# A change to a kernel

A Trainium2 kernel in raw Bass. Each change is traced through the code before it is run; then its result is given, and at the end why.

## The inputs

From the reference program:

~~~python
D_MODEL = 1024
BATCH = 1
SEQ = 256
DEPTH = 4
CTX_LEN = 256
GRID_W = 64
N_MIXERS = 3
WIDTH = D_MODEL
POOL_WINDOWS = (2, 4, 8, 16)
N_POOL_GROUPS = 4
POOL_GROUP = WIDTH // N_POOL_GROUPS
HEAD_DIM = 64
N_HEADS = WIDTH // HEAD_DIM
WIN_ROWS_MAX = 8
WIN_COLS = 16
CONV_WIDTH = 3
EPS = 1e-6
N_POOL_LAYERS = (DEPTH + 2) // 3
N_NA_LAYERS = (DEPTH + 1) // 3
N_CONV_LAYERS = DEPTH // 3
DEPTH_2 = 2
CHUNK = 64
D_HEAD = 64
QBLOCK = 128
ROPE_THETA = 10000.0
A_HEADS = 4
A_DV = 2 * D_HEAD
B_HEADS = 8
B_LOOKBACK = 8
B_BAND = (B_LOOKBACK + 1) * CHUNK
B_MAX_REL = 256
B_REL_SIZE = CHUNK + B_MAX_REL
C_HEADS = 4
C_DV = 2 * D_HEAD
N_BRANCH = 3
D_FF = 2816
A_QK = A_HEADS * 2 * D_HEAD
A_V = A_HEADS * A_DV
B_QKV = B_HEADS * D_HEAD
C_QK = C_HEADS * D_HEAD
C_V = C_HEADS * C_DV
SPLITS = (A_QK, A_QK, A_V, B_QKV, B_QKV, B_QKV, C_QK, C_QK, C_V, C_V, N_BRANCH * D_MODEL)
IN_COLS = sum(SPLITS)
_drawn_inputs = setup_inputs
def setup_inputs(seed=0):
    out = dict(first_inputs(seed))
    for name, value in second_inputs(seed + 1).items():
        if name != "x":
            out[name + "_2"] = value
    return out
def setup_inputs(seed=0):
    import zlib
    import numpy as np
    out = dict(_drawn_inputs(seed))
    spreads = {}
    factors = {'norm_g': 2.746,
     'na_rpb': 8.0,
     'conv_db': 8.0,
     'ffn1_norm_2': 3.905,
     'a_q_norm_2': 7.157,
     'a_k_norm_2': 6.998,
     'a_lambda_k1_2': 3.426,
     'a_subln_2': 13.165,
     'b_q_norm_2': 8.0,
     'b_k_norm_2': 8.0,
     'c_out_norm_2': 6.845,
     'ffn2_norm_2': 3.981,
     'b_rel_bias_2': 3.465}
    for name, (base, spread) in spreads.items():
        noise = np.random.default_rng([zlib.crc32(name.encode()), seed]).standard_normal(out[name].shape)
        drawn = base * np.exp(spread * noise) if base else spread * noise
        out[name] = __import__('jax').numpy.asarray(drawn.astype(out[name].dtype))
    for name, factor in factors.items():
        out[name] = (out[name] * factor).astype(out[name].dtype)
    return out
~~~

## The kernel

This version passes the check below. Parts that the changes do not touch are left out, as marked.

~~~python
from contextlib import ExitStack
import concourse.bass as bass
from concourse import mybir
F32 = mybir.dt.float32
F32R = mybir.dt.float32r
ALU = mybir.AluOpType
ACT = mybir.ActivationFunctionType
AX = mybir.AxisListType
P = 128
D = 1024
SEQ = 256
NT = SEQ // P
KC = D // P
EPS = 1e-6
DEPTH = 4
HD = 64
# ... lines 17 to 21 left out
FF = 2816
FF_PAIRS, FF_REST = 5, 256
IN_COLS = 7680
# ... lines 25 to 33 left out
ADA_ORDER = (0, 2, 1, 3) + tuple(range(4, DEPTH * ADA_COLS))
# ... lines 35 to 37 left out
ADA_SUMMED = (4, 6, 8) + tuple(range(10, DEPTH * ADA_COLS))
def ada_sent(stage, g):
    places = ADA_AT.get(stage, {})
    return [a for at, a in places.items()
            if min(at + (4 if any(at - 6 < p < at for p in places) else 2), GN[stage] - 1) == g]
C_COND, C_FFN1, C_MIX, C_FFN2, C_PSCALE, C_DW, C_DB, C_ADAB, C_NORMG = 0, 16, 32, 48, 64, 80, 104, 112, 208
NCOL = 240
# ... lines 45 to 50 stand in the diff
NA_ROW = 7680
NA_ORDER = (0, 4, 5, 2, 3, 1, 6, 7)
NA_EARLY, NA_LATE = (0, 1), (2, 3)
NA_TURN_BANK = (6, 7, 3, 3)
NA_UNITS = 16
NA_Z_BANK = (3, 5, 6, 7)
# ... lines 57 to 89 left out
    def one(self, what):
        self.n += 1
        self.marks[self.name, what] = self.n
        return 1
    def count(self, what):
        return self.marks.get((self.name, what), 1)
def on(base, step, i):
    return base if i is None else i * step + base
def free(ap, dims, at=0):
    return bass.AP(ap.tensor, ap.offset + at, [list(ap.ap[0])] + [list(d) for d in dims])
def program(nc, I, out, marks):
    na_rows = nc.dram_tensor("na_rows", (GRID_W, NA_ROW), F32, kind="Internal").ap()
    rel_rows = nc.dram_tensor("rel_rows", (LAYERS, P, REL_PITCH), F32, kind="Internal").ap()
    with ExitStack() as ctx:
# ... lines 104 to 110 left out
        act_rows = sb("act_rows", [P, 2 * KC + 24, SEQ])
        full = sb("full", [P, 2048])
        x_res = sb("x_res", [P, NT, D])
        proj = sb("proj", [P, NT * IN_COLS])
# ... lines 115 to 132 left out
        act_rows_r = nc.alloc_sbuf_tensor_at("act_rows_r", [P, 2 * KC + 24, SEQ], F32R, offset=nc.lookup_mloc(act_rows).addr)
        xt_hi, xt_lo = ([act_rows_r[:, (2 * s + low) * KC:(2 * s + low + 1) * KC, :] for s in range(2)] for low in range(2))
        qt, qk_hi = act_rows[:, 2 * KC:2 * KC + 24, :], act_rows_r[:, 2 * KC:2 * KC + 24, :]
# ... lines 136 to 143 left out
        group_used = sem("group_used")
        acc_free = [sem("acc_free0"), sem("acc_free1")]
# ... lines 146 to 153 left out
        pe_done, act_done, dve_done = sem("pe_done"), sem("act_done"), sem("dve_done")
        pe_s, act_s, dve_s, part_s = (Signal(x, n, marks) for x, n in ((pe_done, "pe"), (act_done, "act"), (dve_done, "dve"), (ada_part, "part")))
        def reads(b, i=None):
            return on(b // 2 + 2, 1, i)
# ... lines 158 to 165 left out
        def ada_sum(a, c, dims, at=0):
# ... lines 167 to 171 left out
        def qk_lo_at(chunk):
            base, width = ((0, NA_COLS), (D, NA_COLS), (NA_CTX, 2048))[chunk // 8]
# ... lines 174 to 177 left out
        def qk_lo_pair(k):
            o, width = qk_lo_at(2 * k)
# ... lines 180 to 191 left out
        def na_rows_of(u, dims, at=0):
            where, o = ((full, 0), (full, 1024), (proj, CTX_RES))[u % 3]
            return free(where[:, 0:1], dims, o + at)
        def mix_rows_of(i, dims, c=0, at=0):
            return free(full[:, 0:1], dims, (i % 2) * 768 + c * 384 + at)
# ... lines 197 to 208 left out
        def hidden_ready(engine, name, l, j):
            b = B0[f"{name}_in{l}"] + (2 * (j // 2) + 1 if j < 2 * FF_PAIRS else 2 * FF_PAIRS)
            engine.wait_ge(acc_free[b % 2], reads(b))
        def gate_bank(key, s, nb):
            return nb if key == "p3" else 4 + 2 * s + nb
        def pooled_bank(streams, k, s):
# ... lines 215 to 220 stand in the diff
            return free(proj[:, 0:1], [[1, n]], f // per * POOL_COLS + D + f % per * width)
        def both_streams(chunk, low=False):
            return free(act_rows_r[:, KC * low + chunk, 0:1], [[2 * KC * SEQ, 2], [1, SEQ]])
        def grouped(engine, name, f):
            if f in (3, 7):
                engine.wait_ge(group_used, G0[name + "_grp"] + f // 4 + 1)
            else:
                engine.wait_ge(pe_done, pe_s.count(("gp", name, f)))
        def sum_made(engine, stage, t, nb):
# ... lines 230 to 233 left out
        def x_made(engine, stage, t, nb):
            if t == 1:
                engine.wait_ge(acc_free[(B0[stage] + nb) % 2], reads(B0[stage] + nb))
            else:
                engine.wait_ge(dve_done, dve_s.count(("x", stage, t, nb)))
        def head_rope(m, half=None):
            at, n = ((0, HD) if half is None else (NT * HD + half * 32, 32))
            return free(qt[:, 0:1, 0:1], [[HD, NT], [0, 8], [1, n]], 20 * SEQ + m * 256 + at)
# ... lines 242 to 244 left out
        def decay_of(h):
            return pj((BK, MIX_DECAY)[h % 2], 384, IN_COLS, t=h // 2)
        def end_of(stage):
            return G0[stage] + GN[stage] - 1
        def pj(col, n, width, t=None, at=0, p0=0, p1=P):
            base = proj[p0:p1, 0:1]
            if t is None:
                return free(base, [[width, NT], [1, n]], at + col)
            return free(base, [[1, n]], at + t * width + col)
        block = ctx.enter_context(nc.Block())
        @block.sync
        def _(sp):
# ... lines 257 to 280 left out
            def narrow(w, blocks, nw, stage=None, prev=None, order=None):
                v = w.rearrange("(c p) n -> p c n", p=P)
                def groups(n0, n, i=None):
                    for j in range(n * 4):
                        b = on(n0 + j // 4, 2, i)
                        c = (j % 4) * 2
                        send(v[:, c:c + 2, bass.ds(b * nw, nw)], [[nw, 2], [1, nw]], i)
                if stage:
                    for g in range(4 * blocks):
                        b, c = order[g // 4] if order else g // 4, (g % 4) * 2
                        send(v[:, c:c + 2, b * nw:(b + 1) * nw], [[nw, 2], [1, nw]])
                        if stage == "p0_in" and g == 1:
                            sp.dma_start(free(proj[:, 0:1], [[D, NT], [1, D]], CTX_RES),
                                         I["ctx"].rearrange("a (t p) d -> p (a t) d", p=P)).then_inc(ctx_in, 16)
                            ada_weights(2)
                            ada_weights(3)
                        if g == 7 and prev:
                            for nb in range(2):
                                x_made(sp, prev, 1, nb)
                            if prev == "p0_out":
                                sp.wait_ge(scratch_in, 16)
                                load_bias(0)
                                load_bias(1)
                        for a in ada_sent(stage, g):
                            ada_weights(a)
                    return
                if blocks >= 4:
                    with sp.Fori(0, blocks // 2) as i:
                        groups(0, 2, i)
                    sent[0] += 8 * (blocks // 2 - 1)
                if blocks % 2:
                    groups(blocks - 1, 1)
# ... lines 313 to 326 left out
            def tables_of(l, part):
                if part == 0:
                    for k, name in enumerate(("a_q_norm_2", "a_k_norm_2")):
                        send_table(head_gain[:, k, :], bass.AP(I[name].tensor, l * HD, [[0, P], [1, HD]]))
                    for k, name in enumerate(("b_q_norm_2", "b_k_norm_2")):
                        for p in (0, HD):
                            send_table(mix_cols[p:p + HD, k:k + 1], bass.AP(I[name].tensor, l * HD, [[1, HD], [1, 1]]))
                if part == 1:
                    for h in range(4):
                        send_table(mix_cols[:, 2 + h:3 + h], bass.AP(I["c_out_norm_2"].tensor, l * 512 + h * P, [[1, P], [1, 1]]))
                    send_table(mix_cols[:, 6:7], bass.AP(I["a_subln_2"].tensor, l * 128, [[1, P], [1, 1]]))
# ... lines 338 to 341 left out
                if part == 2:
                    for k, name in enumerate(("a_lambda_q1_2", "a_lambda_k1_2", "a_lambda_q2_2", "a_lambda_k2_2")):
                        send_table(free(qt[:, 0:1, 0:1], [[1, HD]], 22 * SEQ + k * HD), bass.AP(I[name].tensor, l * HD, [[0, P], [1, HD]]))
                    send_table(free(bias[:, 0:1], [[SEQ, 8], [1, SEQ]], 1024), bass.AP(rel_rows.tensor, l * P * REL_PITCH + 128,
                                                                              [[REL_PITCH - 1, P], [REL_HEAD, 8], [1, SEQ]]))
            def keep_rel(l):
# ... lines 348 to 354 stand in the diff
                wide(I["pool_w_out"][j], 8)
            ada_weights(0)
            ada_weights(1, (0, 1))
            sp.wait_ge(param_in, 16 * PARAMS)
            ada_weights(1, (2, 3))
            pool_weights(0, "p0_in")
            narrow(I["na_w_in"][0], 8, 512, "na_in", "p0_out", NA_ORDER)
            for j in range(8):
# ... lines 363 to 365 left out
                send(I["na_w_out"][0][j * P:(j + 1) * P, :], [[1, D]])
                if j in (1, 3):
                    keep_rel(j // 2)
            narrow(I["conv_w_in"][0], 8, 512, "cv_in", "na_out", CV_ORDER)
            wide(I["conv_w_out"][0], 8)
            pool_weights(1, "p3_in", "cv_out")
            for l in range(LAYERS):
                def ffn_weights(gate, up, down, tables=False):
                    vg, vu = (w.rearrange("(c p) n -> p c n", p=P) for w in (gate, up))
                    for pair in range(FF_PAIRS):
                        for v in (vg, vu):
                            for c in range(0, KC, 2):
# ... lines 378 to 380 left out
                    for c in range(0, KC, 4):
# ... lines 382 to 384 left out
                ffn_weights(I["ffn1_w_gate_2"][l], I["ffn1_w_up_2"][l], I["ffn1_w_down_2"][l], tables=True)
# ... lines 386 to 402 left out
        def _(pool):
            def low(g, i=None):
                pool.wait_ge(hi_done, on(g + 1, 8, i))
                s = g % SLOTS
                pool.tensor_tensor(w_lo[:, s, :], raw[:, s, :], w_hi[:, s, :].bitcast(F32),
                                   ALU.subtract).then_inc(lo_done, 1)
            def masked(hp):
                pool.wait_ge(bias_in[hp % 2], 128 * (hp // 2 + 1))
                both = free(bias[:, 0:1], [[SEQ, 4], [1, SEQ]], (hp % 2) * 1024)
                pool.tensor_tensor(both, both, free(na_mask[:, 0:1], [[0, 4], [1, SEQ]]), ALU.add).then_inc(bias_masked, 1)
# ... lines 413 to 429 left out
        def _(act):
            parts = [0]
            def split(n, i=None):
                for _ in range(n):
# ... lines 434 to 438 left out
                    act.activation(w_hi[:, g % SLOTS, :], raw[:, g % SLOTS, :],
                                   ACT.Copy).then_inc(hi_done, 1)
# ... lines 441 to 452 left out
            act.activation(free(cond[:, 0:1, 0:1], [[1, 2], [32, KC]]), free(cols[:, 0:1], [[8, 2], [1, 8]], C_COND), ACT.Silu).then_inc(act_done, act_s.one("cond"))
# ... lines 454 to 474 left out
            def rows_normed(key, t):
                act.wait_ge(dve_done, dve_s.count(("rinv", key, t)))
                act.activation(pj(t * D, D, D, t=0), stream(t), ACT.Copy, scale=rstat[:, t:t + 1]).then_inc(act_done, act_s.one(("xn", key, t)))
# ... lines 478 to 480 left out
            def gained(key, t, u, l):
# ... lines 482 to 487 left out
                last.then_inc(act_done, act_s.one(("full", key, t, u)))
            def high_of_tile(key, t, prev=None, half=None, some=None, by_act=()):
                n = KC // units_of(t)
                for u in some or (range(units_of(t)) if half is None else units_of_half(t, half)):
                    if u in by_act:
                        act.wait_ge(act_done, act_s.count(("full", key, t, u)))
                    else:
                        act.wait_ge(dve_done, dve_s.count(("full", key, t, u)))
                    tile_free(prev, t)
                    act.activation(xt_hi[t // 2][:, u * n:(u + 1) * n, (t % 2) * P:(t % 2 + 1) * P],
                                   ps[:, turn_bank(key, t, u), 0:n * P].rearrange("p (c n) -> p c n", c=n),
                                   ACT.Copy).then_inc(act_done, act_s.one(("xhi", key, t, u)))
            def high_of_normed(key, t, prev, gain, unit=None):
                for u in range(4) if unit is None else (unit,):
# ... lines 502 to 506 left out
                    last.then_inc(act_done, act_s.one(("xhi", key, t, u)))
# ... lines 508 to 536 left out
                high_of_normed(key, 1, prev, gain)
            def gate_rows(key, s=0):
                for nb in range(2):
                    act.wait_ge(pe_done, pe_s.count(("gate", key, s, nb)))
                    o = s * 1024 + nb * 512
                    act.activation(pt[:, o:o + 512], ps[:, gate_bank(key, s, nb), :], ACT.Copy).then_inc(act_done, act_s.one(("gate", key, s, nb)))
# ... lines 543 to 548 stand in the diff
                        act.activation(xt_hi[s][:, 2 * k:2 * k + 2, :], ps[:, pooled_bank(streams, k, s), :].rearrange("p (c n) -> p c n", c=2),
                                       ACT.Copy).then_inc(act_done, act_s.one(("xhi", name + "d", s, k)))
                def gate_silu(n, q):
                    bk = 2 * ((b + n) % 2) + 4 * q
                    return act.activation(pool_gate(4 * (n - 2) + 2 * q, streams, 1024), ps[:, bk:bk + 2, :], ACT.Silu)
                def high_of_z(f):
                    act.wait_ge(dve_done, dve_s.count(("full", name + "z", f if streams > 1 else f | 1)))
# ... lines 556 to 558 left out
                    if streams > 1:
                        act.activation(both_streams(f), ps[:, bank, :].rearrange("p (s n) -> p s n", s=2), ACT.Copy,
                                       scale=scale).then_inc(act_done, act_s.one(("xhi", name + "z", f)))
                    else:
                        act.activation(xt_hi[0][:, f, :], ps[:, bank, f % 2 * SEQ:(f % 2 + 1) * SEQ], ACT.Copy,
                                       scale=scale).then_inc(act_done, act_s.one(("xhi", name + "z", f)))
                for n in range(3):
                    if streams == 1 and n == 0:
                        split(1)
                        load(free(bias[:, 0:1], [[1, 2048]]), I["bands"], table_in)
                        load(free(qt[:, 0:1, 0:1], [[1, D]]), bass.AP(I["final_g"].tensor, 0, [[0, P], [1, D]]), final_gain_in)
# ... lines 570 to 572 left out
                    if n == 2:
                        if streams > 1:
                            load(na_rows[:, 0:NA_HEADS * RPB_HEAD], bass.AP(I["na_rpb"].tensor, 0, [[0, GRID_W], [1, NA_HEADS * RPB_HEAD]]),
# ... lines 576 to 608 left out
            def na_high(k):
                act.wait_ge(pe_done, pe_s.count(("tp", "naq", 0, k)))
                act.activation(qk_hi[:, 2 * k:2 * k + 2, :], ps[:, NA_TURN_BANK[k], :].rearrange("p (c n) -> p c n", c=2),
                               ACT.Copy, scale=0.125).then_inc(act_done, act_s.one(("qk_hi", "na", k)))
            def na_keys_high(n):
                act.wait_ge(group_used, G0["na_in"] + 4 * n + 4)
                for hp in range(4 * n - 12, 4 * n - 8):
                    act.activation(keys_high(hp), ps[:, keys_bank(hp), :].rearrange("p (s n) -> p s n", s=2),
                                   ACT.Copy).then_inc(act_done, act_s.one(("keys", hp)))
            def na_z_high(k):
                act.wait_ge(dve_done, dve_s.count(("na_z", k)))
                act.wait_ge(group_used, end_of("na_in") + 1)
                act.activation(xt_hi[0][:, 2 * k:2 * k + 2, :], ps[:, NA_Z_BANK[k], :].rearrange("p (c n) -> p c n", c=2),
                               ACT.Copy).then_inc(act_done, act_s.one(("xhi", "naz", 0, k)))
# ... lines 623 to 627 left out
            def na_layer():
# ... lines 629 to 637 left out
                for i in range(NA_UNITS + 2):
                    if i < NA_UNITS:
# ... lines 640 to 642 left out
                        act.activation(na_rows_of(i, [[512, 2], [1, 256]], 256), ps[:, 4:6, 256:512],
                                       ACT.Copy).then_inc(act_done, act_s.one(("na_c", i)))
# ... lines 645 to 656 left out
                    if i >= 2:
# ... lines 658 to 661 left out
                        act.activation(pt[:, (u % 2) * 1024 + 512:(u % 2) * 1024 + 1024], ps[:, 7, :],
                                       ACT.Copy).then_inc(act_done, act_s.one(("na_pt", u, 1)))
# ... lines 664 to 671 left out
                act.wait_ge(acc_free[(B0["na_in"] + 7) % 2], reads(B0["na_in"] + 7))
# ... lines 673 to 682 left out
            def conv_layer():
                g, b = G0["cv_in"], B0["cv_in"]
                def high_of_p(k):
                    act.wait_ge(dve_done, dve_s.count(("full", "cvp", 0, k)))
                    act.activation(xt_hi[1][:, 2 * k:2 * k + 2, :], ps[:, CV_P_BANK[k], :].rearrange("p (c n) -> p c n", c=2),
                                   ACT.Copy).then_inc(act_done, act_s.one(("xhi", "cvp", 0, k)))
# ... lines 689 to 703 left out
            def ffn(name, l):
# ... lines 705 to 707 left out
                def pair(n, i=None, ahead=0):
                    split(4 - ahead, i)
                    act.wait_ge(group_used, on(g + 8 * n + 3 + 1, 8, i))
                    rows = pj(0, FF, FF)[:, :, bass.ds(on(n * 512, 512, i), 512)]
# ... lines 712 to 719 left out
                def high_of_hidden(j):
# ... lines 721 to 725 left out
                    act.activation(xt_hi[hidden_buffer(j)][:, 2 * (j % 4):2 * (j % 4) + 2, :], ps[:, 4 + j % 4, :].rearrange(
                        "p (c n) -> p c n", c=2), ACT.Copy).then_inc(act_done, act_s.one(("xhi", key, 0, j)))
# ... lines 728 to 749 left out
            def mix(l):
                stage = f"mix_in{l}"
                g, b = G0[stage], B0[stage]
                def pair_of(n):
                    return ps[:, 2 * ((b + n) % 2):2 * ((b + n) % 2) + 2, :]
# ... lines 755 to 932 left out
        def _(pe):
# ... lines 934 to 986 left out
            def first_block(stage, nw, key, tiles=(0, 1), turns={}):
# ... lines 988 to 990 left out
                for t in tiles:
                    x_made(pe, prev, t, 0)
                    for k in range(4):
# ... lines 994 to 1000 left out
                        if t < 2 or k % 2 == 0:
                            pe.wait_ge(dve_done, dve_s.count(("xt", key, t, k if t < 2 else k // 2)))
# ... lines 1003 to 1009 left out
            def one_block(b, g, nw, tiles, i=None, ada={}, after=None, ctx_key=None, between=None):
                pe.wait_ge(acc_free[(b - 2) % 2], reads(b - 2, i))
                for k in range(4):
                    s = weights(g + k, i)
                    if k in ada and ada[k] not in ADA_SUMMED:
                        modulation(b, ada)
                    for t in tiles:
                        if after is not None and k == (0 if len(tiles) > NT else 1) and t == tiles[-2]:
                            pe.wait_ge(ada_read, after + 1)
                        if ctx_key and k == 0 and t >= 2:
                            if t == 2:
                                for held_bank in range(4, 8):
                                    read_out(held_bank)
                            pe.wait_ge(dve_done, dve_s.count(("xt", ctx_key, t, 1)))
                        for c in range(2):
                            last = mm3(ps[:, bank_of(b, t), 0:nw], t, 2 * k + c, w_hi[:, s, c * nw:(c + 1) * nw],
                                       w_lo[:, s, c * nw:(c + 1) * nw], k == 0 and c == 0, k == 3 and c == 1)
                    last.then_inc(group_used, 1)
                    if k == 1 and between is not None:
                        between()
                if all(a in ADA_SUMMED for a in ada.values()):
                    totals(b, ada, len(tiles))
# ... lines 1032 to 1035 left out
            def modulation(b, ada):
                pe.wait_ge(acc_free[(b - 1) % 2], reads(b - 1))
# ... lines 1038 to 1041 left out
            def streams_product(o, weights_of, chunk, start, stop, streams):
                high, low = (both_streams(chunk), both_streams(chunk, True)) if streams > 1 else (xt_hi[0][:, chunk, :], xt_lo[0][:, chunk, :])
# ... lines 1044 to 1046 left out
            def feature_block(stage, n, streams, between={}):
                b, g, ada, before = B0[stage] + n, G0[stage] + 4 * n, ada_of(stage, n), max(ada_of(stage, n - 1).values(), default=None)
                pe.wait_ge(acc_free[b % 2], reads(b - 2))
                for k in range(4):
                    s = weights(g + k)
                    if k in ada and ada[k] not in ADA_SUMMED:
                        modulation(b, ada)
                    for j in range(4):
                        if before is not None and (k, j) == ((0, 2) if streams > 1 else (1, 0)):
                            pe.wait_ge(ada_read, before + 1)
                        o = ps[:, bank_of(b, j), :] if streams > 1 else ps[:, bank_of(b, j // 2), j % 2 * SEQ:(j % 2 + 1) * SEQ]
                        for c in range(2):
                            first = k == 0 and c == 0 and (streams > 1 or j % 2 == 0)
                            last = streams_product(o, lambda w: w[:, s, c * 512 + j * P:c * 512 + (j + 1) * P], 2 * k + c, first,
                                                   k == 3 and c == 1, streams)
                    last.then_inc(group_used, 1)
                    if k in between:
                        between[k]()
                if all(a in ADA_SUMMED for a in ada.values()):
                    totals(b, ada, 2 * streams)
# ... lines 1067 to 1069 left out
            def start():
                def part(t, k):
                    s = weights(k) if t == 0 else k
                    if t < 2 or k % 2 == 0:
                        pe.wait_ge(dve_done, dve_s.count(("xt", "p0", t, k if t < 2 else k // 2)))
# ... lines 1075 to 1108 left out
            def blocks(stage, n, nw, key, tiles=(0, 1)):
                g, b = G0[stage], B0[stage]
                ada = [ada_of(stage, j) for j in range(n)]
                after = [max(ada[j].values(), default=None) for j in range(n)]
                if stage == "p0_in":
                    start()
                else:
                    first_block(stage, nw, key, tiles)
# ... lines 1117 to 1123 stand in the diff
                            one_block(b + 2 + j, g + 8 + 4 * j, nw, tiles, i=i)
                else:
                    for j in range(2, n // 2 * 2):
                        one_block(b + j, g + 4 * j, nw, tiles, ada=ada[j], after=after[j - 1])
                if n % 2:
                    one_block(b + n - 1, g + 4 * (n - 1), nw, tiles)
            def last_chunks(stage, key, k0, k1, tiles, place, then, buf=None):
                g, b = G0[stage], B0[stage]
                turn_at = k0 + (1 if stage[0] in "fm" else 2)
                for t in tiles:
                    for nb in range(2):
                        for k in range(k0, k1):
# ... lines 1136 to 1142 left out
                            if t == tiles[0] and nb == 0:
                                pe.wait_ge(lo_done, g + k + 1)
                                if k % 2 == 0:
                                    pe.wait_ge(dve_done, dve_s.count(("xt", key, 0, k // 2)))
# ... lines 1147 to 1170 left out
            def pool_layer(name, l, streams):
# ... lines 1172 to 1175 left out
                def pooled(k):
                    for s in range(streams):
                        bank = pooled_bank(streams, k, s)
                        read_out(bank)
                        for c in range(2):
                            for t in range(NT):
                                lo, hi = ((0, P + POOL_REACH), (P - POOL_REACH, SEQ))[t]
                                last = pe.matmul(ps[:, bank, c * SEQ + lo:c * SEQ + hi],
                                                 pj((2 * k + c) * P, P, POOL_COLS, t=t, at=s * 2 * POOL_COLS),
                                                 free(bias[:, 0:1], [[1, hi - lo]], k * 512 + t * SEQ + lo), start=t == 0, stop=t == 1,
                                                 skip_group_check=True)
                        last.then_inc(pe_done, pe_s.one(("tp", name + "d", s, k)))
                        held[bank] = (dve_s, ("xt", name + "d", s, k))
                def first_pooled():
                    pe.wait_ge(acc_free[bi % 2], reads(bi + 2))
                    if streams > 1:
                        pe.wait_ge(const_in, 64)
# ... lines 1193 to 1212 stand in the diff
                        if f == 0:
                            pe.wait_ge(ada_read, max(ADA_AT["p0_in"].values()) + 1)
                        if f == 2:
                            pe.wait_ge(act_done, act_s.count(("silu", name)))
                        read_out(bank)
# ... lines 1218 to 1229 left out
                    held[bank] = (dve_s, ("xt", name + "z", 0, k) if f % 2 else ("xte", name, f))
                go, bo = G0[name + "_out"], B0[name + "_out"]
                pe.wait_ge(acc_free[(bi + 1) % 2], reads(bi + 3))
                for bank in range(4):
                    read_out(bank)
                def out_group(k, some):
                    s = weights(go + k) if some[0] == 0 else (go + k) % SLOTS
                    if some[0] == 0:
                        pe.wait_ge(dve_done, dve_s.count(("xt", name + "z", 0, k // 2) if k % 2 else ("xte", name, k)))
# ... lines 1239 to 1256 left out
            def na_scores(u):
# ... lines 1258 to 1260 left out
                for part, kc in ((0, key_chunk(hp)), (1, key_chunk(hp) + 4)):
                    for term in range(3):
                        for c in range(2):
                            rows = slice(c * HD, (c + 1) * HD)
# ... lines 1265 to 1293 left out
            def na_layer():
# ... lines 1295 to 1308 left out
                pe.wait_ge(acc_free[(b + 3) % 2], reads(b + 3))
# ... lines 1310 to 1317 left out
                def out_group(k):
                    if k == 0:
                        for n in (6, 7):
                            pe.wait_ge(acc_free[(b + n) % 2], reads(b + n))
# ... lines 1322 to 1325 left out
                    if k % 2 == 0:
                        pe.wait_ge(dve_done, dve_s.count(("xt", "naz", 0, k // 2)))
# ... lines 1328 to 1337 left out
                def gate_part(i):
                    n, k, t = 6 + i // 8, (i // 2) % 4, i % 2
                    if i % 8 == 0:
                        pe.wait_ge(acc_free[(b + 4 + 2 * (n - 6)) % 2], reads(b + 4 + 2 * (n - 6)))
# ... lines 1342 to 1344 left out
                for i in range(NA_UNITS + 2):
                    if i < NA_UNITS:
                        if i == 0:
                            pe.wait_ge(acc_free[(b + 4) % 2], reads(b + 4))
# ... lines 1349 to 1364 left out
                    if 1 <= i <= len(NA_LATE):
                        if i == 1:
                            pe.wait_ge(acc_free[(b + 5) % 2], reads(b + 5))
# ... lines 1368 to 1376 left out
            def conv_layer():
# ... lines 1378 to 1390 left out
                pe.wait_ge(acc_free[(b + 6) % 2], reads(b + 6))
                for k in range(4):
                    s = weights(go + k)
                    if k % 2 == 0:
                        pe.wait_ge(dve_done, dve_s.count(("xt", "cvp", 0, k // 2)))
                    for nb in range(2):
                        if k == 0 and nb == 1:
                            pe.wait_ge(acc_free[(b + 7) % 2], reads(b + 7))
# ... lines 1399 to 1445 left out
            def mix(l):
# ... lines 1447 to 1465 left out
                def scores(i):
                    for k in {0: range(4), 4: range(4, 8), 8: (8, 9)}.get(i, ()):
                        reader = act_s if k < 4 else dve_s
                        pe.wait_ge(reader.sem, reader.count(("qt", l, k)))
# ... lines 1470 to 1477 left out
                    for o, still, moving in parts:
                        for c in range(2):
                            rows = slice(c * HD, (c + 1) * HD)
# ... lines 1481 to 1537 left out
                def branch_group(j, k):
                    s = weights(gb + 2 * j + k)
                    _, _, hi, lo = MIX_Y[j % 3]
                    for t in range(NT):
                        o, at = ps[:, 4 + 2 * (j % 2) + t, :], slice(t * P, (t + 1) * P)
                        for c in range(2):
                            f = 2 * k + c
                            w, low = w_hi[:, s, c * 512:(c + 1) * 512], w_lo[:, s, c * 512:(c + 1) * 512]
# ... lines 1546 to 1601 left out
        def _(dve):
# ... lines 1603 to 1613 left out
            def ada_block(a, bank):
                n, to = conditions(a), 4 * ADA_ORDER[a]
# ... lines 1616 to 1623 left out
                dve.tensor_tensor(mods[:, to:to + 4, 0:n], free(ps[:, bank, 0:1], [[32, 4], [1, n]], P),
                                  free(cols[:, 0:1], [[1, 4], [0, n]], C_ADAB + to), ALU.add).then_inc(ada_read, 1)
            def ada_summed(a, bank, between=None):
# ... lines 1627 to 1629 left out
                for c in range(n):
                    for m in range(KC):
# ... lines 1632 to 1643 left out
                        else:
                            to = acc if m < KC - 1 else ada_sum(a, c, [[1, 512]])
# ... lines 1646 to 1652 left out
            def ada_sums(stage, n, tiles, between=None):
                b, some = B0[stage] + n, list(ada_of(stage, n).values())
                if some:
                    dve.wait_ge(acc_free[(b - 1) % 2], reads(b - 1))
# ... lines 1657 to 1670 left out
            def layer_gains(l):
                dve.wait_ge(ada_read, ADA_COLS * l + 4)
                for c in range(2 if l < 2 else 1):
                    dve.scalar_tensor_tensor(
                        out=gains[:, l, c, :], in0=mods[:, 24 * l + 8:24 * l + 16, c], scalar=1.0,
                        in1=cols[:, C_NORMG + 8 * l:C_NORMG + 8 * l + 8], op0=ALU.add, op1=ALU.mult).then_inc(dve_done, dve_s.one(("gains", l, c)))
                dve.wait_ge(dve_done, dve_s.count(("gains", l, 1 if l < 2 else 0)))
            def first_gains(half):
                dve.wait_ge(ada_read, 2 * half + 2)
                at = 4 * half
                for c in range(2):
                    dve.scalar_tensor_tensor(
                        out=gains[:, 0, c, at:at + 4], in0=mods[:, 8 + at:12 + at, c], scalar=1.0, in1=cols[:, C_NORMG + at:C_NORMG + at + 4],
                        op0=ALU.add, op1=ALU.mult).then_inc(dve_done, dve_s.one(("first_gains", half, c)))
# ... lines 1685 to 1695 left out
            def sum_of_squares(key, t):
                dve.wait_ge(act_done, act_s.count(("ss", key, t, 0)))
                dve.tensor_scalar(stat[:, 8 + t:9 + t], stat[:, 2 * t:2 * t + 1], 1.0 / D, EPS, ALU.mult,
                                  ALU.add).then_inc(dve_done, dve_s.one(("ssb", key, t)))
            def scaled_tile(key, t, scale, shift, half=None):
                n = KC // units_of(t)
                some = range(units_of(t)) if half is None else units_of_half(t, half)
                for u in some:
# ... lines 1704 to 1707 left out
                    last.then_inc(dve_done, dve_s.one(("full", key, t, u)))
# ... lines 1709 to 1711 left out
            def full_units(key, t, units, scale, shift):
                n = KC // units_of(t)
                for u in units:
# ... lines 1715 to 1718 left out
                    last.then_inc(dve_done, dve_s.one(("full", key, t, u)))
            def low_of_tile(key, t, u, n):
                dve.wait_ge(act_done, act_s.count(("xhi", key, t, u)))
                at = (slice(None), slice(u * n, (u + 1) * n), slice((t % 2) * P, (t % 2 + 1) * P))
                dve.tensor_tensor(xt_lo[t // 2][at], ps[:, turn_bank(key, t, u), 0:n * P].rearrange("p (c n) -> p c n", c=n),
                                  xt_hi[t // 2][at].bitcast(F32), ALU.subtract).then_inc(dve_done, dve_s.one(("xt", key, t, u)))
            def low_of_normed(key, t, gain, unit=None):
                for u in range(4) if unit is None else (unit,):
                    dve.wait_ge(act_done, act_s.count(("xhi", key, t, u)))
# ... lines 1728 to 1732 left out
                    last.then_inc(dve_done, dve_s.one(("xt", key, t, u)))
            def modulated(l):
                return (lambda s, f: gains[:, l, s, f:f + 1]), (lambda s, f: mods[:, 24 * l + f, s:s + 1])
            def low_of_qk(key, k, scale=0.125):
                dve.wait_ge(act_done, act_s.count(("qk_hi", key, k)))
                dve.scalar_tensor_tensor(out=qk_lo_pair(k), in0=ps[:, NA_TURN_BANK[k], :].rearrange("p (c n) -> p c n", c=2),
                                         scalar=scale, in1=qk_hi[:, 2 * k:2 * k + 2, :].bitcast(F32), op0=ALU.mult,
                                         op1=ALU.subtract).then_inc(dve_done, dve_s.one(("qk_lo", key, k)))
            def pair_of(b, s=0):
                k = 4 * s + 2 * (b % 2)
                return ps[:, k:k + 2, :]
# ... lines 1744 to 1790 left out
            def after_half(key, prev, factor, gain):
# ... lines 1792 to 1795 left out
                half_sum(prev, 1, 0, factor)
                low_of_normed(key, 0, gain)
                half_sum(prev, 1, 1, factor)
                sum_of_squares(key, 1)
                x_made(dve, prev, 1, 1)
                normed(key, 1)
# ... lines 1802 to 1808 stand in the diff
                                          xt_hi[s][:, 2 * k:2 * k + 2, :].bitcast(F32), ALU.subtract).then_inc(dve_done, dve_s.one(("xt", name + "d", s, k)))
                def z_made(f):
                    grouped(dve, name, f)
                    dve.wait_ge(acc_free[(b + f // 4) % 2], reads(b + 2 + f // 4))
                    bank = pool_features(f, streams)
                    v = ps[:, bank, :]
                    dve.tensor_tensor(v, v, pool_gate(f if streams > 1 else f - 1, streams), ALU.mult).then_inc(dve_done, dve_s.one(("full", name + "z", f)))
                def z_low(f):
                    dve.wait_ge(act_done, act_s.count(("xhi", name + "z", f if streams > 1 else f | 1)))
                    bank = pool_features(f, streams)
                    scale = cols[:, C_PSCALE + 8 * j + f:C_PSCALE + 8 * j + f + 1]
                    if streams > 1:
                        last = dve.scalar_tensor_tensor(out=both_streams(f, True), in0=ps[:, bank, :].rearrange("p (s n) -> p s n", s=2), scalar=scale,
                                                        in1=both_streams(f).bitcast(F32), op0=ALU.mult, op1=ALU.subtract)
                    else:
                        last = dve.scalar_tensor_tensor(out=xt_lo[0][:, f, :], in0=ps[:, bank, f % 2 * SEQ:(f % 2 + 1) * SEQ], scalar=scale,
                                                        in1=xt_hi[0][:, f, :].bitcast(F32), op0=ALU.mult, op1=ALU.subtract)
# ... lines 1826 to 1836 stand in the diff
                    pooled_low(0)
                pooled_low(1)
                pooled_low(2)
                ada_turns(name + "_in", 3, 2 * streams)
                pooled_low(3)
                if streams > 1:
# ... lines 1843 to 1855 left out
            def na_layer():
                g, b = G0["na_in"], B0["na_in"]
                for n in range(6):
# ... lines 1859 to 1862 left out
                    if n in (3, 4):
                        for hp in range(4 * n - 12, 4 * n - 8):
                            dve.wait_ge(act_done, act_s.count(("keys", hp)))
                            last = dve.tensor_tensor(keys_low(hp), ps[:, keys_bank(hp), :].rearrange("p (s n) -> p s n", s=2),
                                                     keys_high(hp).bitcast(F32), ALU.subtract)
# ... lines 1868 to 1894 left out
                def gate_scaled(k):
                    n = 6 + k // 2
                    dve.wait_ge(acc_free[(b + n) % 2], reads(b + n))
# ... lines 1898 to 1905 left out
                def gated(k):
# ... lines 1907 to 1909 left out
                    dve.tensor_tensor(z, z, pj(k * SEQ, SEQ, NA_COLS), ALU.mult).then_inc(dve_done, dve_s.one(("na_z", k)))
                def z_low(k):
                    dve.wait_ge(act_done, act_s.count(("xhi", "naz", 0, k)))
                    dve.tensor_tensor(xt_lo[0][:, 2 * k:2 * k + 2, :], ps[:, NA_Z_BANK[k], :].rearrange("p (c n) -> p c n", c=2),
                                      xt_hi[0][:, 2 * k:2 * k + 2, :].bitcast(F32), ALU.subtract)\
                       .then_inc(dve_done, dve_s.one(("xt", "naz", 0, k)))
                for i in range(NA_UNITS + 2):
                    if i < NA_UNITS:
# ... lines 1918 to 1922 left out
                        dve.tensor_tensor(na_rows_of(i, [[512, 2], [1, SEQ]]), ps[:, 4:6, 0:SEQ],
                                          free(bias[:, 0:1], [[512, 2], [1, SEQ]], ((i // 2) % 2) * 1024 + (i % 2) * SEQ),
                                          ALU.add).then_inc(dve_done, dve_s.one(("na_l", i)))
# ... lines 1926 to 1952 left out
            def conv_layer():
# ... lines 1954 to 1956 left out
                def copied(n):
                    dve.wait_ge(group_used, g + 4 * n + 3 + 1)
                    dve.tensor_copy(rows_of(n), pair_of(b + n)).then_inc(acc_free[(b + n) % 2], 1)
                def z_made(n):
                    dve.wait_ge(group_used, g + 4 * n + 3 + 1)
                    dve.wait_ge(acc_free[(b + n - 1) % 2], reads(b + n - 1))
                    dve.tensor_tensor(rows_of(n - 1), rows_of(n - 1), pair_of(b + n), ALU.mult).then_inc(acc_free[(b + n) % 2], 1)
                def z_turned(h, some):
                    dve.wait_ge(acc_free[(b + 2 * h + 1) % 2], reads(b + 2 * h + 1))
# ... lines 1966 to 1986 left out
                def p_made(h):
                    for n in (4 + 2 * h, 5 + 2 * h):
                        dve.wait_ge(acc_free[(b + n) % 2], reads(b + n))
                    a = rows_of(4 + 2 * h)
                    dve.tensor_tensor(a, a, rows_of(5 + 2 * h), ALU.mult).then_inc(dve_done, dve_s.one(("cv_p", h)))
                def times_conv(k):
                    dve.wait_ge(pe_done, pe_s.count(("tp", "cvp", 0, k)))
                    v = ps[:, CV_P_BANK[k], :]
                    dve.tensor_tensor(v, v, free(proj[:, 0:1], [[1, 512]], CONV_Y + k * 512), ALU.mult)                       .then_inc(dve_done, dve_s.one(("full", "cvp", 0, k)))
                def low_of_p(k):
                    dve.wait_ge(act_done, act_s.count(("xhi", "cvp", 0, k)))
                    dve.tensor_tensor(xt_lo[1][:, 2 * k:2 * k + 2, :], ps[:, CV_P_BANK[k], :].rearrange("p (c n) -> p c n", c=2),
                                      xt_hi[1][:, 2 * k:2 * k + 2, :].bitcast(F32), ALU.subtract)                       .then_inc(dve_done, dve_s.one(("xt", "cvp", 0, k)))
                dve.memset(free(proj[:, 0:1], [[ZT_ROW, 8], [1, 1]], ZT), 0.0)
                dve.memset(free(proj[:, 0:1], [[ZT_ROW, 8], [1, 1]], ZT + SEQ + 1), 0.0).then_inc(dve_done, dve_s.one("cv_pad"))
# ... lines 2002 to 2029 left out
            def ffn(name, l):
# ... lines 2031 to 2041 left out
                def turned(k):
# ... lines 2043 to 2047 left out
                    for i in range(4):
                        for q in range(4):
                            rows = free(proj[32 * i:32 * i + 32, 0:1], [[P, n], [FF, NT], [1, 32]], 4 * k * P + 32 * q)
                            to = free(ps[32 * q:32 * q + 32, 4 + 2 * (k % 2), 0:1], [[SEQ, n], [P, NT], [1, 32]], 32 * i)
# ... lines 2052 to 2135 left out
                dve.tensor_tensor(k, k, head_rstd(0), ALU.mult).then_inc(dve_done, dve_s.one(("rows", l, 0)))
# ... lines 2137 to 2448 left out
~~~

## The check

Each version is built for the chip and then run in the instruction-level simulator with its race detector on. The run must end, and the outputs must be finite and agree with the reference within bounds. A version can fail by a data race, a semaphore race, a deadlock, NaN or inf, wrong values, a read of memory that it has not written, or a refusal by the build. The simulator fills memory that was never written with NaN and refuses most reads of bytes that still belong to an earlier tile. The race detector takes semaphore waits and drains, with what follows from them, as order. Queue order serves between TensorE's matmuls and transposes, except in the row-tile case below; on another engine it does not order a compute instruction's write after an earlier compute instruction's read, whatever the distance. It also counts as data races, when nothing orders them, two engines on one PSUM bank and 32-partition quadrant, reads included; two matmuls from different row tiles of one tiling mode into one bank and quadrant; and two Pool instructions in which different Q7 cores both read or both write the same 16 partitions, the cores being counted from each operand's start partition. A wait on an engine's compute instruction covers its earlier compute instructions. Most reads of SBUF or PSUM bytes last written under another tensor's name are refused, padding included.

## Change 1, to the kernel above

~~~diff
--- before.py
+++ after.py
@@ -45,6 +45,7 @@
 AQ, AK, AV, BQ, BK, BV, CQ, CK, CV, CG, GATES = 0, 512, 1024, 1536, 2048, 2560, 3072, 3328, 3584, 4096, 4608
 NA_COLS, NA_CTX, CTX_RES = 4096, 8192, 12288
 POOL_COLS = 2048
+POOL_ORDER = (1, 0, 2, 3)
 POOL_WINDOWS = (2, 4, 8, 16)
 POOL_REACH = max(POOL_WINDOWS) // 2
 ZT, ZT_ROW, CONV_Y = 8192, SEQ + 2, 8192 + 8 * (SEQ + 2)
@@ -215,6 +216,13 @@
             return s if streams > 1 else (4, 6, 5, 7)[k]
         def pool_features(f, streams):
             return 4 + f % 4 if streams > 1 else pooled_bank(1, f // 2, 0)
+        def pool_rows(where, streams, c0, n, t0, width):
+            at = {"h": 8, "two": 16, "four": 4}[where]
+            return free(qt[:, 0:1, 0:1], [[SEQ, n * streams], [1, width]], (at + c0 * streams) * SEQ + t0)
+        def pooled_rows(k, streams):
+            return pool_rows("four" if k else "two", streams, 0, 2, 0, SEQ)
+        def pooled_out(k, streams, low=False):
+            return free(act_rows_r[:, KC * low + 2 * k, 0:1], [[SEQ, 2], [2 * KC * SEQ, streams], [1, SEQ]])
         def pool_gate(f, streams, n=512):
             width = SEQ * streams
             per = 1024 // width
@@ -348,7 +356,7 @@
                 for o, n in ((0, REL_ROW), (REL_ROW, REL_PITCH - REL_ROW)):
                     sp.dma_start(rel_rows[l, :, o:o + n], bass.AP(I["rel"].tensor, l * REL_ROW, [[0, P], [1, n]])).then_inc(rel_in, 16)
             def pool_weights(j, stage, prev=None):
-                narrow(I["pool_w_in"][j], 4, 512, stage, prev)
+                narrow(I["pool_w_in"][j], 4, 512, stage, prev, POOL_ORDER)
                 grp = I["pool_w_grp"][j].rearrange("g (c p) n -> p g c n", p=P)
                 for h in range(2):
                     send(grp[:, 2 * h:2 * h + 2], [[512, 2], [256, 2], [1, 256]])
@@ -543,6 +551,12 @@
             def pool_layer(name, j, streams):
                 g, b = G0[name + "_in"], B0[name + "_in"]
                 def pooled_high(k):
+                    if k < 2:
+                        act.wait_ge(dve_done, dve_s.count(("pooled", name, k)))
+                        act.wait_ge(group_used, g + 12 + k + 1)
+                        act.activation(pooled_out(k, streams), pooled_rows(k, streams).rearrange("p (c s) n -> p c s n", c=2),
+                                       ACT.Copy).then_inc(act_done, act_s.one(("xhi", name + "d", 0, k)))
+                        return
                     for s in range(streams):
                         act.wait_ge(pe_done, pe_s.count(("tp", name + "d", s, k)))
                         act.wait_ge(group_used, g + 12 + k + 1)
@@ -1117,7 +1131,10 @@
                 if len(tiles) > 2:
                     for bank in range(4, 8):
                         read_out(bank)
-                one_block(b + 1, g + 4, nw, tiles, ada=ada[1])
+                if stage[0] == "p":
+                    feature_block(stage, 1, len(tiles) // 2)
+                else:
+                    one_block(b + 1, g + 4, nw, tiles, ada=ada[1])
                 if n >= 6 and stage not in ADA_AT:
                     with pe.Fori(0, n // 2 - 1) as i:
                         for j in range(2):
@@ -1193,20 +1210,18 @@
                     else:
                         pe.wait_ge(table_in, 16)
                         pe.wait_ge(ada_read, DEPTH * ADA_COLS)
-                    pooled(0)
-                def third_pooled():
                     pooled(2)
                     if streams == 1:
                         gates(name, l)
                 feature_block(stage, 2, streams)
-                feature_block(stage, 3, streams, {0: first_pooled, 1: lambda: pooled(1), 2: third_pooled, 3: lambda: pooled(3)})
+                feature_block(stage, 3, streams, {1: first_pooled, 3: lambda: pooled(3)})
                 g = G0[name + "_grp"]
                 for f in range(8):
                     k = f // 2
                     if f % 4 == 0:
                         s = weights(g + f // 4)
                     if f % 2 == 0:
-                        for st in range(streams):
+                        for st in range(streams if k > 1 else 1):
                             pe.wait_ge(dve_done, dve_s.count(("xt", name + "d", st, k)))
                     bank = pool_features(f, streams)
                     if streams > 1:
@@ -1802,7 +1817,39 @@
                 low_of_normed(key, 1, gain)
             def pool_layer(name, l, j, streams):
                 g, b = G0[name + "_in"], B0[name + "_in"]
+                def pooling():
+                    def two(c, n, t, width):
+                        return pool_rows("two", streams, c, n, t, width)
+                    def four(t, width):
+                        return pool_rows("four", streams, 0, 2, t, width)
+                    def rows(c, t, width):
+                        return pool_rows("h", streams, c, 2, t, width)
+                    def ends(where, c):
+                        return free(pool_rows(where, streams, c, 2, 1, 1), [[SEQ, 2 * streams], [SEQ - 2, 2]])
+                    dve.wait_ge(acc_free[(b + 1) % 2], reads(b + 1))
+                    dve.tensor_copy(two(2, 2, 0, 1), rows(2, 0, 1))
+                    dve.tensor_tensor(two(0, 2, 0, 1), rows(0, 0, 1), rows(0, 0, 1), ALU.subtract)
+                    dve.tensor_tensor(two(0, 4, 1, SEQ - 1), pool_rows("h", streams, 0, 4, 0, SEQ - 1), pool_rows("h", streams, 0, 4, 1, SEQ - 1),
+                                      ALU.add).then_inc(dve_done, dve_s.one(("pool2", name)))
+                    dve.wait_ge(dve_done, dve_s.count(("pool2", name)))
+                    dve.tensor_tensor(four(SEQ - 1, 1), two(2, 2, SEQ - 2, 1), rows(2, SEQ - 1, 1), ALU.add)
+                    dve.tensor_tensor(four(1, SEQ - 2), two(2, 2, 0, SEQ - 2), two(2, 2, 2, SEQ - 2), ALU.add)\
+                        .then_inc(dve_done, dve_s.one(("pool4", name)))
+                    dve.scalar_tensor_tensor(out=two(0, 2, 1, SEQ - 1), in0=two(0, 2, 1, SEQ - 1), scalar=1.0 / 2, in1=rows(0, 1, SEQ - 1),
+                                             op0=ALU.mult, op1=ALU.subtract).then_inc(dve_done, dve_s.one(("pooled", name, 0)))
+                    dve.wait_ge(dve_done, dve_s.count(("pool4", name)))
+                    dve.scalar_tensor_tensor(out=four(0, 1), in0=two(2, 2, 1, 1), scalar=1.0 / 2, in1=rows(2, 0, 1),
+                                             op0=ALU.mult, op1=ALU.subtract)
+                    dve.scalar_tensor_tensor(out=ends("four", 0), in0=ends("four", 0), scalar=1.0 / 3, in1=ends("h", 2),
+                                             op0=ALU.mult, op1=ALU.subtract)
+                    dve.scalar_tensor_tensor(out=four(2, SEQ - 3), in0=four(2, SEQ - 3), scalar=1.0 / 4, in1=rows(2, 2, SEQ - 3),
+                                             op0=ALU.mult, op1=ALU.subtract).then_inc(dve_done, dve_s.one(("pooled", name, 1)))
                 def pooled_low(k):
+                    if k < 2:
+                        dve.wait_ge(act_done, act_s.count(("xhi", name + "d", 0, k)))
+                        dve.tensor_tensor(pooled_out(k, streams, True), pooled_rows(k, streams).rearrange("p (c s) n -> p c s n", c=2),
+                                          pooled_out(k, streams).bitcast(F32), ALU.subtract).then_inc(dve_done, dve_s.one(("xt", name + "d", 0, k)))
+                        return
                     for s in range(streams):
                         dve.wait_ge(act_done, act_s.count(("xhi", name + "d", s, k)))
                         dve.tensor_tensor(xt_lo[s][:, 2 * k:2 * k + 2, :], ps[:, pooled_bank(streams, k, s), :].rearrange("p (c n) -> p c n", c=2),
@@ -1826,11 +1873,14 @@
                     last.then_inc(dve_done, dve_s.one(("xt", name + "z", 0, f // 2) if f % 2 else ("xte", name, f)))
                 for n in range(3):
                     ada_beside(name + "_in", n, 2 * streams)
-                    if n < 2:
-                        dve.wait_ge(group_used, g + 4 * n + 3 + 1)
-                        for s in range(streams):
-                            last = dve.tensor_copy(pj(n * 512, 512, POOL_COLS, at=s * 2 * POOL_COLS), pair_of(b + n, s))
-                        last.then_inc(acc_free[(b + n) % 2], 1)
+                    if n == 2:
+                        pooling()
+                        continue
+                    dve.wait_ge(group_used, g + 4 * n + 3 + 1)
+                    for s in range(streams):
+                        to = free(qt[:, 0:1, 0:1], [[512, 2], [1, 512]], (8 + 4 * s) * SEQ) if n else pj(512, 512, POOL_COLS, at=s * 2 * POOL_COLS)
+                        last = dve.tensor_copy(to, pair_of(b + n, s))
+                    last.then_inc(acc_free[(b + n) % 2], 1)
                 if streams > 1:
                     ada_sums(name + "_in", 3, 2 * streams, lambda: pooled_low(0))
                 else:
~~~

### Trace

1. The hunks in order.
 - POOL_ORDER = (1, 0, 2, 3) is a new constant.
 - New helpers: `pool_rows` (qt rows: "h" from 8, "two" from 16, "four" from 4), `pooled_rows`, and `pooled_out` (act_rows_r, chunks 2k and 2k+1 of each stream).
 - `narrow` for pool_w_in takes POOL_ORDER.
 - ACT `pooled_high` for k < 2 reads qt, writes act_rows_r, and waits on dve_done and group_used.
 - PE block 1 of a pool stage becomes a `feature_block`.
 - PE drops pooled(0), pooled(1) and `third_pooled`. `first_pooled` moves to k = 1 of block 3 and does pooled(2). The group product waits once instead of per stream for k ≤ 1.
 - DVE gains `pooling()` and a k < 2 branch in `pooled_low`.
 - The DVE copy of block 1 goes to qt rows 8 + 4s. Block 0 goes to columns 512 onwards of proj.

2. Weight order. `send(v[:, c:c + 2, b * nw:(b + 1) * nw]...)` with `b = order[g // 4]` makes groups 0-3 carry columns 512-1023 and groups 4-7 carry columns 0-511. Block 0 therefore yields the width-8 and width-16 features, copied to `pj(512, 512, POOL_COLS, ...)`. pooled(2) reads `(2 * k + c) * P` = 512 and 640, and pooled(3) reads 768 and 896. The two sides agree.

3. Layout of block 1, two streams. In `feature_block`, `o = ps[:, bank_of(b, j), :]` is one feature with both streams, 2 × 256. The pair of banks read by `pair_of(b + n, s)` holds two such features. The copy puts them at rows 8 + 4s to 11 + 4s as f0s0, f0s1, f1s0, f1s1. `pool_rows` indexes `at + c0 * streams`, which is the same order provided that `bank_of` pairs j the way `pair_of` does; its definition is left out. With one stream, rows 8 to 11 hold features 0 to 3.

4. Pooling arithmetic. two(t) = h(t-1) + h(t). four(t) = two(t-1) + two(t+1) covers t-2 to t+1. At t = 255, two(254) + h(255) is three terms, and `ends` touches t = 1 and t = 255 (offset 1, step 254) with 1/3. At t = 0, two(1)/2 is used, and t = 2 to 254 take 1/4. Window 2 at t = 0 is set to h - h = 0, as a count of 1 requires. In-place and chained DVE reads are covered by `dve_s.count(("pool2", name))` and `("pool4", name)`. The values are right as long as the source rows are sound.

5. Who else owns qt rows 4 to 15? `qt = act_rows[:, 2 * KC:2 * KC + 24, :]`, so qt row q is act_rows row 16 + q. `xt_hi, xt_lo` take rows `(2 * s + low) * KC` onwards: xt_hi[0] 0-7, xt_lo[0] 8-15, xt_hi[1] 16-23, xt_lo[1] 24-31. act_rows_r is allocated at act_rows' own address. Hence "h" with two streams, qt rows 8-15, is act_rows rows 24-31: exactly xt_lo[1], 8 chunks of 1 KiB per partition. "four", qt rows 4-7, is act_rows rows 20-23: xt_hi[1] chunks 4-7. "two", rows 32-39, is clear of both.

6. Is xt[1] live then? With streams > 1, `both_streams(chunk, low)` starts at row `KC * low + chunk` with a step of 2 * KC * SEQ. Its low form reads rows 8 + chunk and 24 + chunk. `streams_product` forms high and low from it, and `feature_block(stage, 2, streams)` and `feature_block(stage, 3, streams, ...)` follow block 1 and walk chunks 0 to 7. So both blocks still need xt_lo[1] and xt_hi[1].

7. Does a wait hold PE back, or the copy? At n = 1 DVE waits `group_used, g + 4 * n + 3 + 1` = g + 8, the end of block 1, then writes rows 24-27 (s = 0) and 28-31 (s = 1). That says nothing of groups 8-15. PE enters block 2 on `acc_free[b % 2]` with `reads(b - 2)`, which is block 0's copy. The `ada_read` wait in block 2 answers DVE work issued ahead of block 1's copy (`ada_beside` precedes it in the loop) and comes only at j = 2 of k = 0, so j = 0 and 1 are already past. `weights` is left out, but block 2's weights feed from DMA, ACT and Pool. No printed line orders block 2's first reads against the copy.

8. A run for p0_in: group 7 ends and group_used is g + 8. PE starts group 8 with chunk 0, reading row 24 as xt_lo[1]. DVE, on the same semaphore, starts writing row 24. Whichever comes second is unordered with the first. Block 3 does wait for block 1's copy, `acc_free` at `reads(b - 2)`, and then reads h values in place of the low parts. Those bytes were last written through act_rows while the read is through act_rows_r, a second refusal.

9. "four" repeats it. `pooling()` waits only `acc_free[(b + 1) % 2]` at `reads(b + 1)`, DVE's own increment, then writes rows 20-23 while blocks 2 and 3 read xt_hi[1] chunks 4-7. This too is unordered.

10. The layer with one stream (p3). `xt_hi[0]` and `xt_lo[0]` occupy rows 0-15 only. final_g, D floats from qt row 0, takes qt rows 0-3, and "four" begins at 4. No clash appears there.

11. The remaining hunks. `pooled_high(k)` waits g + 12 + k + 1, so block 3's group k has consumed chunks 2k and 2k+1 before `pooled_out` overwrites them. `first_pooled` keeps its acc_free and const_in or table_in waits. The single wait for k < 2 matches the single signal `("xt", name + "d", 0, k)`. The ACT and DVE operands are SBUF fp32 views with at most three free dimensions. No cycle of waits shows in the printed lines.

12. Weighing. The overlap in the two-stream layer is certain and unordered on every schedule, from the first group of block 2. The refused read under another name and the wrong values come from the same bytes. The forecast is a data race between DVE's copy into qt rows 8-15 and TensorE's reads of xt_lo[1].

Verdict before the run: it fails with a data race (chance of passing: 4 in 100).

### Result

The version failed with a data race.

~~~text
RaceCondition: Single-core race (core 0)
WRITE(act_rows) without proper synchronization with prior op READ(act_rows_r_50) which is PE instruction #397, but this WRITE is only synchronized with PE instructions through #394.
Prior Instruction I-4922 :  PE Matmult out=[dt.float32@ps_set:[[4096, 128], [1, 512]]] in=[dt.float32r@act_rows_r_50_set+2048:[[10240, 128], [4096, 2], [1, 256]], dt.float32r@w_hi_set:[[8192, 128], [1, 128]]] start_tensor_calc=False stop_tensor_calc=False tile_size=(128, 128) tile_position=(0, 0) 
Current Instruction I-13700 : DVE TensorCopy wait:S[group_used]>=8 out=[dt.float32@act_rows_set+6144:[[10240, 128], [1, 1024]]] in=[dt.float32@ps_set+1024:[[4096, 128], [1, 1024]]] 
~~~

## Trying a fix

Steps 5 to 8 found it: DVE's copy, released by `group_used` >= 8, writes `act_rows` from element 6144, row 24, unordered with PE #397's read. Step 9's "four" overlaps likewise. Both need rows outside `xt`; `proj` columns 0-511, which this change vacated, hold eight.

~~~diff
--- before.py
+++ after.py
@@ -218,8 +218,9 @@
             return 4 + f % 4 if streams > 1 else pooled_bank(1, f // 2, 0)
         def pool_rows(where, streams, c0, n, t0, width):
-            at = {"h": 8, "two": 16, "four": 4}[where]
-            return free(qt[:, 0:1, 0:1], [[SEQ, n * streams], [1, width]], (at + c0 * streams) * SEQ + t0)
+            base, pitch, at = (qt[:, 0:1, 0:1], 2 * SEQ, 16 * SEQ) if where == "two" else (proj[:, 0:1], POOL_COLS, 0)
+            return free(base, [[pitch, n * streams // 2], [SEQ, 2], [1, width]], at + c0 * streams // 2 * pitch + t0)
         def pooled_rows(k, streams):
-            return pool_rows("four" if k else "two", streams, 0, 2, 0, SEQ)
+            rows = pool_rows("four" if k else "two", streams, 0, 2, 0, SEQ)
+            return rows if streams > 1 else rows.rearrange("p s c n -> p c s n")
         def pooled_out(k, streams, low=False):
             return free(act_rows_r[:, KC * low + 2 * k, 0:1], [[SEQ, 2], [2 * KC * SEQ, streams], [1, SEQ]])
@@ -555,5 +556,5 @@
                         act.wait_ge(dve_done, dve_s.count(("pooled", name, k)))
                         act.wait_ge(group_used, g + 12 + k + 1)
-                        act.activation(pooled_out(k, streams), pooled_rows(k, streams).rearrange("p (c s) n -> p c s n", c=2),
+                        act.activation(pooled_out(k, streams), pooled_rows(k, streams),
                                        ACT.Copy).then_inc(act_done, act_s.one(("xhi", name + "d", 0, k)))
                         return
@@ -1826,5 +1827,5 @@
                         return pool_rows("h", streams, c, 2, t, width)
                     def ends(where, c):
-                        return free(pool_rows(where, streams, c, 2, 1, 1), [[SEQ, 2 * streams], [SEQ - 2, 2]])
+                        return free(pool_rows(where, streams, c, 2, 1, 1), [[POOL_COLS, streams], [SEQ, 2], [SEQ - 2, 2]])
                     dve.wait_ge(acc_free[(b + 1) % 2], reads(b + 1))
                     dve.tensor_copy(two(2, 2, 0, 1), rows(2, 0, 1))
@@ -1833,9 +1834,10 @@
                                       ALU.add).then_inc(dve_done, dve_s.one(("pool2", name)))
                     dve.wait_ge(dve_done, dve_s.count(("pool2", name)))
+                    dve.scalar_tensor_tensor(out=two(0, 2, 1, SEQ - 1), in0=two(0, 2, 1, SEQ - 1), scalar=1.0 / 2, in1=rows(0, 1, SEQ - 1),
+                                             op0=ALU.mult, op1=ALU.subtract).then_inc(dve_done, dve_s.one(("pooled", name, 0)))
+                    dve.wait_ge(dve_done, dve_s.count(("pooled", name, 0)))
                     dve.tensor_tensor(four(SEQ - 1, 1), two(2, 2, SEQ - 2, 1), rows(2, SEQ - 1, 1), ALU.add)
                     dve.tensor_tensor(four(1, SEQ - 2), two(2, 2, 0, SEQ - 2), two(2, 2, 2, SEQ - 2), ALU.add)\
                         .then_inc(dve_done, dve_s.one(("pool4", name)))
-                    dve.scalar_tensor_tensor(out=two(0, 2, 1, SEQ - 1), in0=two(0, 2, 1, SEQ - 1), scalar=1.0 / 2, in1=rows(0, 1, SEQ - 1),
-                                             op0=ALU.mult, op1=ALU.subtract).then_inc(dve_done, dve_s.one(("pooled", name, 0)))
                     dve.wait_ge(dve_done, dve_s.count(("pool4", name)))
                     dve.scalar_tensor_tensor(out=four(0, 1), in0=two(2, 2, 1, 1), scalar=1.0 / 2, in1=rows(2, 0, 1),
@@ -1848,5 +1850,5 @@
                     if k < 2:
                         dve.wait_ge(act_done, act_s.count(("xhi", name + "d", 0, k)))
-                        dve.tensor_tensor(pooled_out(k, streams, True), pooled_rows(k, streams).rearrange("p (c s) n -> p c s n", c=2),
+                        dve.tensor_tensor(pooled_out(k, streams, True), pooled_rows(k, streams),
                                           pooled_out(k, streams).bitcast(F32), ALU.subtract).then_inc(dve_done, dve_s.one(("xt", name + "d", 0, k)))
                         return
@@ -1879,6 +1881,5 @@
                     dve.wait_ge(group_used, g + 4 * n + 3 + 1)
                     for s in range(streams):
-                        to = free(qt[:, 0:1, 0:1], [[512, 2], [1, 512]], (8 + 4 * s) * SEQ) if n else pj(512, 512, POOL_COLS, at=s * 2 * POOL_COLS)
-                        last = dve.tensor_copy(to, pair_of(b + n, s))
+                        last = dve.tensor_copy(pj((1 - n) * 512, 512, POOL_COLS, at=s * 2 * POOL_COLS), pair_of(b + n, s))
                     last.then_inc(acc_free[(b + n) % 2], 1)
                 if streams > 1:
~~~

Block 1's rows go to four 512-column strips that the earlier kernel already held for pooling. "four" reuses the first two features' rows once a wait on ("pooled", name, 0) has ended their reads, so DVE writes no `xt` bytes before block 3 is done with them. New risks are operands with three free dimensions and the strip arithmetic. Left-out users of `qt` rows 16-23, or the placing of `pooled_high`, could show a second fault. Chance of passing: 66 in 100.

The patched version was refused by the build.

~~~text
AssertionError: scalar_tensor_tensor: in1 lowers to [[15360, 128], [2048, 2], [256, 2], [1, 255]], which has 3 free dimensions of more than one element; the compiler back end takes at most two besides the partition dimension (contiguous dimensions merge: slice or rearrange the operand so that they do, or issue one scalar_tensor_tensor per outer index) (the compiler back end: "ScalarTensorTensor instruction requires 2D or 3D inputs")
  line 1617, in program: @block.vector
  line 2395, in _: pool_layer("p0", 0, 0, 2)
  line 1879, in pool_layer: pooling()
  line 1836, in pooling: dve.scalar_tensor_tensor(out=two(0, 2, 1, SEQ - 1), in0=two(0, 2, 1, SEQ - 1), scalar=1.0 / 2, in1=rows(0, 1, SEQ - 1),
~~~

### A second try, on top of the first

The first try's cause is not tested yet: the build refused its patch before any run. Its strips made the source of `scalar_tensor_tensor` [[2048, 2], [256, 2], [1, 255]] with two streams: strip, row within the strip, position. A pitch of 2048 against two rows of 256 does not merge, and this instruction takes two free dimensions of more than one element. The "ends" product, [[2048, 2], [256, 2], [254, 2]], and the one over SEQ - 3 positions have the same slip. A repair has to issue these products one per strip, as the message offers, and leave the increments on the last strip's instruction. The strips are disjoint, so no wait is needed between them. The other operations in `pooling()` are copies and `tensor_tensor`, whose operands `pooled_out` already gave three free dimensions in a version that was built.

~~~diff
--- before.py
+++ after.py
@@ -1828,4 +1828,9 @@
                     def ends(where, c):
                         return free(pool_rows(where, streams, c, 2, 1, 1), [[POOL_COLS, streams], [SEQ, 2], [SEQ - 2, 2]])
+                    def less(to, sums, scale, own):
+                        for i in range(streams):
+                            last = dve.scalar_tensor_tensor(out=to[:, i], in0=sums[:, i], scalar=scale, in1=own[:, i],
+                                                            op0=ALU.mult, op1=ALU.subtract)
+                        return last
                     dve.wait_ge(acc_free[(b + 1) % 2], reads(b + 1))
                     dve.tensor_copy(two(2, 2, 0, 1), rows(2, 0, 1))
@@ -1834,6 +1839,6 @@
                                       ALU.add).then_inc(dve_done, dve_s.one(("pool2", name)))
                     dve.wait_ge(dve_done, dve_s.count(("pool2", name)))
-                    dve.scalar_tensor_tensor(out=two(0, 2, 1, SEQ - 1), in0=two(0, 2, 1, SEQ - 1), scalar=1.0 / 2, in1=rows(0, 1, SEQ - 1),
-                                             op0=ALU.mult, op1=ALU.subtract).then_inc(dve_done, dve_s.one(("pooled", name, 0)))
+                    less(two(0, 2, 1, SEQ - 1), two(0, 2, 1, SEQ - 1), 1.0 / 2, rows(0, 1, SEQ - 1))\
+                        .then_inc(dve_done, dve_s.one(("pooled", name, 0)))
                     dve.wait_ge(dve_done, dve_s.count(("pooled", name, 0)))
                     dve.tensor_tensor(four(SEQ - 1, 1), two(2, 2, SEQ - 2, 1), rows(2, SEQ - 1, 1), ALU.add)
@@ -1841,10 +1846,7 @@
                         .then_inc(dve_done, dve_s.one(("pool4", name)))
                     dve.wait_ge(dve_done, dve_s.count(("pool4", name)))
-                    dve.scalar_tensor_tensor(out=four(0, 1), in0=two(2, 2, 1, 1), scalar=1.0 / 2, in1=rows(2, 0, 1),
-                                             op0=ALU.mult, op1=ALU.subtract)
-                    dve.scalar_tensor_tensor(out=ends("four", 0), in0=ends("four", 0), scalar=1.0 / 3, in1=ends("h", 2),
-                                             op0=ALU.mult, op1=ALU.subtract)
-                    dve.scalar_tensor_tensor(out=four(2, SEQ - 3), in0=four(2, SEQ - 3), scalar=1.0 / 4, in1=rows(2, 2, SEQ - 3),
-                                             op0=ALU.mult, op1=ALU.subtract).then_inc(dve_done, dve_s.one(("pooled", name, 1)))
+                    less(four(0, 1), two(2, 2, 1, 1), 1.0 / 2, rows(2, 0, 1))
+                    less(ends("four", 0), ends("four", 0), 1.0 / 3, ends("h", 2))
+                    less(four(2, SEQ - 3), four(2, SEQ - 3), 1.0 / 4, rows(2, 2, SEQ - 3)).then_inc(dve_done, dve_s.one(("pooled", name, 1)))
                 def pooled_low(k):
                     if k < 2:
~~~

Indexing the strip leaves two free dimensions in every `scalar_tensor_tensor`, and the last strip's increment covers the earlier one, as waits on an engine's instruction do. Both layers have `streams` strips for two features, so the loop covers all rows. The risk left is what the refusal hid: whether ACT's copy takes the strided source, whether left-out lines use `qt` rows 16-23 meanwhile, and any fault later in the pool layer. Chance of passing: 68 in 100.

The patched version passed the check.

The passing run confirms the cause and the patch: block 1's features and "four" now lie in `proj`, off the `xt` rows that blocks 2 and 3 read. This cures the fault. The second try's "has to" was too strict: one instruction per strip is only one of the ways that the refusal offers. It was not run on a chip. The change stays, at the price of a DVE wait on `("pooled", name, 0)` before "four" overwrites its rows, and one `scalar_tensor_tensor` per strip. No run tested that wait alone.

## Why change 1 failed

The deciding rule is the check's: semaphore waits and drains, with what follows from them, order engines, so a wait for one block's end says nothing of the next block's reads. Before the change, this copy went to `proj`, which those matmuls do not read.

A chip would be harmed. The Trainium skill's overview calls unsynchronised access by independent engines a real hazard, and block 3, which waits for this copy, would read features as low parts.

The trace in hindsight. The forecast was right. Steps 5 to 7 decided it: rows 24 to 31 are `xt_lo[1]`, and g + 8, with the message's 8 so g = 0, does not cover block 2. Step 9 is false in "waits only `acc_free[(b + 1) % 2]`": before "four" is written, `pooling()` also waits for `("pool2", name)`, though both are DVE's own increments. `ada_beside` also runs before `pooling()` at `n` = 2 and its waits are left out, so step 9's "unordered" rests on unprinted lines as far as block 2 goes; no message reported "four". The patched version is free of that overlap, since "four" reuses the first two features' strips in `proj`. Step 8's refusal under another name was not reached, and goes too. Step 3's doubt over `bank_of` is not settled by the race message, which shows the copy reading from bank 2, as `pair_of` gives, but no block 1 matmul; the passing run supports the pairing. Step 7's `ada_read` remark rests on the left-out `ada_beside`. Step 11's "SBUF fp32 views" is false of `pooled_out`, a view of the F32R tensor `act_rows_r`; nothing in the verdict hangs on it.

To carry over. When a copy's destination moves into an aliased buffer, convert both views to the same row numbers and find which later matmul blocks still read those rows. A wait for the block just finished does not cover the blocks after it that use the same operand.
